# A change to a kernel

A Trainium2 kernel in raw Bass for eight cores. Each change is traced through the code before it is run; then its result is given, and at the end why.

## The inputs

From the reference program:

~~~python
D_MODEL = 1024
BATCH = 4
SEQ = 4096
DEPTH = 2
PLE_DIM = 256
POOL_WINDOWS = (2, 4, 8, 16)
N_POOL_GROUPS = 4
POOL_WIDTH = D_MODEL
POOL_GROUP_DIM = POOL_WIDTH // N_POOL_GROUPS
SGU_WIDTH = D_MODEL
SGU_CHUNK = 128
SGU_GROUPS = 8
SGU_GROUP_DIM = SGU_WIDTH // SGU_GROUPS
N_BRANCH = 2
IN_WIDTH = POOL_WIDTH + 2 * SGU_WIDTH + N_BRANCH * D_MODEL
D_FF = 4 * D_MODEL
EPS = 1e-6
kernel_name = "hybrid_pool_sgu_gated_block"
def setup_inputs(seed: int = 0) -> dict:
    key = jax.random.key(seed)
    ks = jax.random.split(key, 24)
    def nrm(k, shape, scale):
        return jax.random.normal(k, shape, jnp.float32) * scale
    def gain(k, shape):
        return 1.0 + 0.05 * jax.random.normal(k, shape, jnp.float32)
    L, D = DEPTH, D_MODEL
    return {
        "x": nrm(ks[0], (BATCH, SEQ, D), 1.0),
        "p": nrm(ks[1], (DEPTH, BATCH, SEQ, PLE_DIM), 1.0),
        "pre_mix_g": gain(ks[2], (L, D)),
        "w_in": nrm(ks[3], (L, D, IN_WIDTH), D ** -0.5),
        "b_in": nrm(ks[4], (L, IN_WIDTH), 0.02),
        "pool_w": nrm(ks[5], (L, N_POOL_GROUPS, POOL_GROUP_DIM, POOL_GROUP_DIM), POOL_GROUP_DIM ** -0.5),
        "pool_scale": gain(ks[6], (L, POOL_WIDTH)),
        "sgu_ln_g": gain(ks[7], (L, SGU_WIDTH)),
        "sgu_ln_b": nrm(ks[8], (L, SGU_WIDTH), 0.02),
        "sgu_w_s": nrm(ks[9], (L, SGU_GROUPS, SGU_CHUNK, SGU_CHUNK), SGU_CHUNK ** -0.5),
        "sgu_b_s": 1.0 + 0.1 * jax.random.normal(ks[10], (L, SGU_GROUPS, SGU_CHUNK), jnp.float32),
        "w_pa": nrm(ks[11], (L, POOL_WIDTH, D), POOL_WIDTH ** -0.5),
        "w_pb": nrm(ks[12], (L, SGU_WIDTH, D), SGU_WIDTH ** -0.5),
        "w_o": nrm(ks[13], (L, D, D), D ** -0.5),
        "post_mix_g": gain(ks[14], (L, D)),
        "pre_ffn_g": gain(ks[15], (L, D)),
        "w_ff1": nrm(ks[16], (L, D, D_FF), D ** -0.5),
        "w_ff2": nrm(ks[17], (L, D_FF, D), D_FF ** -0.5),
        "post_ffn_g": gain(ks[18], (L, D)),
        "w_ple_gate": nrm(ks[19], (L, D, D), D ** -0.5),
        "w_ple_proj": nrm(ks[20], (L, PLE_DIM, D), PLE_DIM ** -0.5),
        "post_ple_g": gain(ks[21], (L, D)),
    }
~~~

## The kernel

This version passes the check below. Parts that the changes do not touch are left out, as marked.

~~~python
import numpy as np
import concourse.bass as bass
import concourse.mybir as mybir
from contextlib import ExitStack
from concourse.bass_utils import run_bass_kernel_spmd
F32 = mybir.dt.float32
BF16 = mybir.dt.bfloat16
AF = mybir.ActivationFunctionType
ALU = mybir.AluOpType
D = 1024
L = 2
NCORES = 8
OWN = 2048
HALO = 128
NTOK = OWN + HALO
TT = 512
NTILE = 4
NPASS = NTILE // 2 * L
OWN0 = 32
COLS = OWN0 + TT
EPS = 1e-6
NBLK = 36
NCONST = L * 96 + 128 + 80
NWBUF = 4
BLK = 4096
# ... lines 26 to 31 stand in the diff
PRE, MIX, EPSN, FFO, PLE = range(5)
GRP = (1, 2, 4, 4, 1)
class Sig:
    def __init__(self, handle, per, step=1):
        self.h, self.step, self.n = handle, step, 0
        per = per if isinstance(per, (list, tuple)) else [per] * NPASS
# ... lines 38 to 40 left out
    def hit(self, p, i):
        self.n += 1
        assert self.n == self.base[p] + i + 1, (self.n, p, i)
        return self.h
# ... lines 45 to 47 left out
    def hit(self):
        self.n += 1
        return self.h
# ... lines 51 to 55 left out
    def wait_ge(self, sem, value):
        if self.seen.get(sem.name, 0) < value:
            self.seen[sem.name] = value
            self.e.wait_ge(sem, value)
# ... lines 60 to 65 left out
class Span:
    def __init__(self, p, s):
# ... lines 68 to 71 left out
        self.r = (16 if self.halo and self.l == 0 else OWN0, COLS)
        self.pr = (16 if self.halo else OWN0, COLS)
        self.n = self.r[1] - self.r[0]
        self.cbs, self.zcbs, self.pcbs = blocks(*self.r), blocks(*self.zr), blocks(*self.pr)
        self.early = self.st > 0 and self.l == 0
        self.last = self.l == L - 1
# ... lines 78 to 84 stand in the diff
class Stream:
    def __init__(self, sb, s):
        n = "AB"[s]
        self.s = s
        self.xoff = 16 if s == A else 32
        self.X = sb("X" + n, [128, 8, COLS - self.xoff], F32)
        self.off = [(0 if i in (0, 6) else 16) if s == A else 32 for i in range(7)]
        w5 = 8 * (COLS - self.off[5])
        both = sb("U56" + n, [128, w5 + 8 * (COLS - self.off[6])], BF16)
        self.U = [sb("U%d%s" % (i, n), [128, 8 * (COLS - self.off[i])], BF16)[:, :] for i in range(5)]
# ... lines 95 to 98 left out
    def u(self, i, c, a, b):
        w, o = COLS - self.off[i], self.off[i]
        return self.U[i][:, c * w + a - o: c * w + b - o]
    def flat(self, i, b0, n, dt=F32):
        ap = self.U[i][:, b0 // 2: b0 // 2 + n * (2 if dt == F32 else 1)]
        return ap.bitcast(F32) if dt == F32 else ap
    def f(self, units, c, a, b, nch=1):
        i, o = units[c // 4], self.off[units[c // 4]]
        ap = self.U[i].bitcast(F32).rearrange("p (c t) -> p c t", c=4)
        if nch == 1:
            return ap[:, c % 4, a - o: b - o]
        return ap[:, c % 4: c % 4 + nch, a - o: b - o]
    def x(self, c, a, b):
        return self.X[:, c, a - self.xoff: b - self.xoff]
# ... lines 113 to 125 left out
    def zslot(self, n):
        w = COLS - self.zoff
        return self.flat(6, n % self.zslots * w * 4, w)
def view(ap, cbl):
    return ap if len(cbl) == 1 else ap.rearrange("p (b w) -> p b w", b=2)
# ... lines 131 to 136 stand in the diff
    if j == MIX:
        return dc // 2
    return (4 if j == EPSN else 10) + 3 * (dc // 4) + dc % 4 - 1
def build_nc():
    nc = bass.Bass("TRN2", target_bir_lowering=False)
    xT = nc.dram_tensor("xT", [128, 8, NTOK], F32, kind="ExternalInput").ap()
    pT = nc.dram_tensor("pT", [L, 128, 2, NTOK], F32, kind="ExternalInput").ap()
    wst = nc.dram_tensor("wst", [L, NBLK, 128, BLK], F32, kind="ExternalInput").ap()
    cpack_d = nc.dram_tensor("cpack", [128, NCONST], F32, kind="ExternalInput").ap()
    bvbc_d = nc.dram_tensor("bvbc", [128, L * 1024], F32, kind="ExternalInput").ap()
    wsT_d = nc.dram_tensor("wsT", [128, L * 1024], F32, kind="ExternalInput").ap()
# ... lines 148 to 153 stand in the diff
        def sem(name):
            return es.enter_context(nc.semaphore(name))
        def sig(name, per):
            return Sig(sem(name), per)
# ... lines 158 to 166 stand in the diff
        CM = CPACK[:, L * 96:L * 96 + 128]
        PC = CPACK[:, L * 96 + 128:NCONST]
        ONEB = sb("ONEB", [128, 128], BF16)
        EPSC = sb("EPSC", [128, 1], F32)
        EPSD = sb("EPSD", [128, 1], F32)
        TMP = sb("TMP", [128, 3, 528], F32)
# ... lines 173 to 180 left out
        PS = es.enter_context(nc.psum_tensor("PS", [128, 8, 512], F32))
        S = (Stream(sb, A), Stream(sb, B))
# ... lines 183 to 187 left out
        WSF = S[A].flat(2, 0, 1024)
        WSLOW = S[A].flat(2, 6336, 1024, BF16)
        w_in = [Steps(sem("w%d" % i)) for i in range(NWBUF)]
        s_cst, s_xh, s_w0 = sem("cst"), sem("xh"), sem("w0first")
        s_x0 = [[sem("x0%s%d" % (n, d)) for d in range(4)] for n in "AB"]
        s_x1, s_out = [sem("x1A"), sem("x1B")], [sem("outA"), sem("outB")]
        s_early = [[sem("early%s%d" % (n, h)) for h in range(2)] for n in "AB"]
# ... lines 195 to 216 stand in the diff
        dHh, dNmr, dGh = sig("dHh", [9, 0, 0, 0]), sig("dNmr", 1), sig("dGh", [16, 0, 0, 0])
        dStep = Steps(sem("dStep"))
        def cv(l, vi, c):
            col = (l * 8 + vi) * 8 + c
            return CV[:, col:col + 1]
# ... lines 222 to 224 left out
        def ps(key, cbl):
            bks, w = tile[key], cbl[0][1]
            if len(bks) == 1:
# ... lines 228 to 233 stand in the diff
                if of is not None and j == first:
                    return of[B](p, 3)
            if j in (U1, Z1, GA1, GB1):
                return {U1: mU, Z1: mZ, GA1: mGA, GB1: mGB}[j][B](p, 7)
            if j == POOLW:
# ... lines 239 to 246 left out
        def tensor_program(e):
# ... lines 248 to 250 left out
            def banks(n, *ends):
                b = nxt[0] if nxt[0] + n <= 8 else 0
                nxt[0] = (b + n) % 8
                for bk in range(b, b + n):
                    for of in ring[bk]:
                        q.wait_ge(*of)
                    ring[bk] = ends
                return list(range(b, b + n))
            def block(p, j):
                i = BLOCK_AT[p, j]
                q.wait_ge(w_in[i % NWBUF].h, 16 * (i // NWBUF + 1))
                return i % NWBUF
# ... lines 263 to 280 left out
            def side(key, of, s, p, i0, b, rhs, ready, ends, cbl, between=None):
                per = 4 // len(cbl)
                for f0 in range(0, 4, per):
                    for fi in range(f0, f0 + per):
                        tile[key, s, p, i0 + fi] = banks(len(cbl), *ends(i0 + fi))
                    for k in range(8):
                        q.wait_ge(*ready(k))
                        for fi in range(f0, f0 + per):
                            for bk, (c0, w) in zip(tile[key, s, p, i0 + fi], cbl):
                                m = e.matmul(PS[:, bk, 0:w], WB[:, b, k * 512 + fi * 128: k * 512 + (fi + 1) * 128],
                                             rhs(k, c0, c0 + w), start=(k == 0), stop=(k == 7))
                            if k == 7:
# ... lines 293 to 298 stand in the diff
                end = {PRE: aRs[s](p, 0), MIX: aRs[s](p, 2), EPSN: dEp[s](p, 0), FFO: dEp[s](p, 2), PLE: aRs[s](p, 6)}[j]
                bks = tile["S%d" % j, s, p, 0] = banks(len(cbl), end)
                n = 8 // GRP[j]
                for c in range(n):
                    if GRP[j] == 1:
                        q.wait_ge(*aSq[s](p, 8 * j + c))
                    else:
                        q.wait_ge(*dSq[s](p, dsq(j, GRP[j] * (c + 1) - 1)))
                    for bk, (c0, w) in zip(bks, cbl):
                        m = e.matmul(PS[:, bk, 0:w], ONEB[:], S[s].u(1, c, c0, c0 + w), start=(c == 0), stop=(c == n - 1))
                m.then_inc(mS[s].hit(p, j), 1)
            def keep_warm(n):
                bk = banks(1)[0]
                for _ in range(n):
                    e.matmul(PS[:, bk, 0:128], ONEB[:], ONEB[:], start=True, stop=True)
            def mask_totals(p):
                q.wait_ge(*dWs(p, 2))
                for hh in range(2):
                    bk = banks(1, dMask(p, 4 * hh + 3))[0]
# ... lines 318 to 321 left out
            def halo_sums():
                q.wait_ge(*aHalo(0, 0))
                bk = banks(1, aHalo(0, 1))[0]
# ... lines 325 to 328 left out
            def halo_heads():
                q.wait_ge(*aN[A](0, 0))
                bk = banks(1, dGh(0, 14))[0]
# ... lines 332 to 336 left out
            def v_stage(s, p):
# ... lines 338 to 340 left out
                for c in g.chunks:
                    for half in range(2):
                        b = block(p, V0 + half)
                        i = 2 * (c - g.c0) + half
                        bk = banks(1, dVb[s](p, i))[0]
# ... lines 346 to 351 left out
            def sgu_head(s, p, h):
                for c in range(4):
                    q.wait_ge(*aN[s](p, c - SPAN[p][s].c0))
                bk = banks(1, dGa[s](p, h))[0]
                tile["SG", s, p, h] = [bk]
# ... lines 357 to 360 left out
            def fold(p):
                bp = block(p, POOLW)
                q.wait_ge(*dFold(p, 7))
                for half in range(2):
                    bw = block(p, PA0 + half)
                    for g in range(4):
                        for cc in range(2):
                            n = half * 4 + g
                            i = 2 * n + cc
                            bk = banks(1, aFold(p, n) if cc else dFold(p, 8 + n))[0]
# ... lines 371 to 399 left out
            for p in range(NPASS):
# ... lines 401 to 460 left out
                def o_ends(s, j):
                    def ends(i):
# ... lines 463 to 489 left out
                def ff2(s, j):
                    rows("F2", mF2, s, p, j, block(p, FF2 + j), lambda k, c0, c1: S[s].u(2 + k // 8, k % 8, c0, c1),
                         lambda k: dF[s](p, k), o_ends(s, FFO), SPAN[p][s].cbs, [0], 32, 128)
# ... lines 493 to 498 left out
                ff1(B, 2)
                ff1(A, 3, [0, 1])
                sums(B, p, EPSN)
# ... lines 502 to 513 stand in the diff
                    sums(A, p + 1, PRE)
                    mask_totals(p + 1)
            sums(B, NPASS - 1, PLE)
        def scalar_program(e):
            q = Waiter(e)
            def square(s, p, j, dc):
                g, T = SPAN[p][s], S[s]
                a, b = g.pr if j == PRE else g.r
                cbl = blocks(a, a + 1)
                if j == PRE:
                    src = T.x(dc, a, b)
                    if g.early:
                        src = T.f((5, 6), dc, a, b)
# ... lines 527 to 529 left out
                    else:
                        q.wait_ge(*dR[s](p - 1, 8 + dc))
                elif j == EPSN:
                    src = T.x(dc, a, b)
                    q.wait_ge(*dR[s](p, dc // 2))
# ... lines 535 to 540 stand in the diff
                    q.wait_ge(*(mO if j == MIX else mF2)[s](p, dc))
                if GRP[j] == 1:
                    out = T.u(1, dc, a, b)
                elif GRP[j] == 2:
                    out = T.part(2 + dc % 2, a, b)
                    if dc >= 2:
                        q.wait_ge(*dSq[s](p, dsq(j, dc - 1 - dc % 2)))
                else:
                    out = T.part(sq_parts(dc), a, b)
                    if dc >= 3:
                        q.wait_ge(*dSq[s](p, dsq(j, {3: 1, 4: 3, 5: 3, 6: 3, 7: 5}[dc])))
                e.activation(out=view(out, cbl), in_=src, func=AF.Square).then_inc(aSq[s].hit(p, 8 * j + dc), 1)
            def o_copy(s, p, j, oc):
                g = SPAN[p][s]
                q.wait_ge(*(mO if j == MIX else mF2)[s](p, oc))
# ... lines 556 to 561 stand in the diff
                    o_copy(s, p, j, oc)
            def rs_ln(s, p, j):
                g = SPAN[p][s]
# ... lines 565 to 567 left out
                if j == FFO:
                    q.wait_ge(*dEp[s](p, 2))
                    e.activation(out=rb, in_=rb, func=AF.Ln, scale=1.0).then_inc(aRs[s].hit(p, n), 1)
                else:
                    if j == PRE and g.early:
                        q.wait_ge(*dM[s](p - 1, 11))
                    q.wait_ge(*mS[s](p, j))
                    e.activation(out=view(rb, cbl), in_=ps(("S%d" % j, s, p, 0), cbl), func=AF.Ln, bias=EPSC[:, 0:1],
                                 scale=1.0 / D).then_inc(aRs[s].hit(p, n), 1)
# ... lines 577 to 582 left out
            def rsqrt(s, p, j):
                rs_ln(s, p, j)
                rs_exp(s, p, j)
# ... lines 586 to 590 left out
            def u(s, p, *every):
                for i in every:
                    in_chunk("U", mU, aU, AF.Gelu_apprx_tanh, 3, 8, s, p, i)
# ... lines 594 to 600 left out
            def z(s, p, *every):
                g, T = SPAN[p][s], S[s]
# ... lines 603 to 612 left out
            def v(s, p, *every):
                g = SPAN[p][s]
                for i in every:
                    c, half = i // 2 + g.c0, i % 2
# ... lines 617 to 629 left out
            def h_copy(s, p, *every):
                g = SPAN[p][s]
                for dc in every:
                    q.wait_ge(*dR[s](p, dc // 2))
                    e.activation(out=S[s].u(0, dc, *g.r), in_=S[s].x(dc, *g.r), func=AF.Identity,
                                 scale=cv(g.l, V_PREFFN, dc)).then_inc(aH[s].hit(p, dc), 1)
            def x_copy(s, p, *every):
                g = SPAN[p][s]
                for dc in every:
                    q.wait_ge(*dR[s](p, 4 + dc // 2))
                    e.activation(out=S[s].u(2, dc, *g.r), in_=S[s].x(dc, *g.r), func=AF.Copy).then_inc(aX[s].hit(p, dc), 1)
# ... lines 641 to 661 left out
            def squares(s, p, j, *every):
                for dc in every:
                    square(s, p, j, dc)
# ... lines 665 to 685 left out
            for p in range(NPASS):
# ... lines 687 to 798 left out
                squares(B, p, EPSN, 6)
                relu(B, p, 6)
                squares(B, p, EPSN, 7)
                relu(B, p, *range(7, 12))
                relu(A, p, *range(12, 24))
# ... lines 804 to 818 stand in the diff
                squares(A, p, PLE, 0)
                x_copy(B, p, 0)
                gate(A, p, 3)
                squares(A, p, PLE, 1)
                x_copy(B, p, 1, 2)
# ... lines 824 to 865 left out
        def vector_program(e):
            q = Waiter(e)
            def h_norm(s, p, *every):
                g, T = SPAN[p][s], S[s]
                a, b = g.pr
                for dc in every:
                    q.wait_ge(*aRs[s](p, 1))
                    src = T.f((5, 6), dc, a, b) if g.early else T.x(dc, a, b)
                    e.scalar_tensor_tensor(out=T.u(0, dc, a, b), in0=src, scalar=cv(g.l, V_PREMIX, dc), in1=T.rb(a, b),
                                           op0=ALU.mult, op1=ALU.mult).then_inc(dH[s].hit(p, dc), 1)
            def halo_norm():
                q.wait_ge(*aHalo(0, 2))
                for dc in range(8):
                    e.scalar_tensor_tensor(out=HH[:, dc, :], in0=XH[:, dc, :], scalar=cv(0, V_PREMIX, dc), in1=RBH,
                                           op0=ALU.mult, op1=ALU.mult).then_inc(dHh.hit(0, dc), 1)
                q.wait_ge(*dHh(0, 7))
                h3 = S[A].U[0].rearrange("p (c t) -> p c t", c=8)
                e.tensor_copy(out=h3[:, :, 0:16], in_=HH[:, :, 96:112]).then_inc(dHh.hit(0, 8), 1)
            def sgu_mask(p):
                w3 = WSF.rearrange("p (h t) -> p h t", h=8)
                q.wait_ge(*s_ws(p, 0))
# ... lines 887 to 896 stand in the diff
                    q.wait_ge(*mMask(p, h // 4))
                    sl = slice(h * 128, (h + 1) * 128)
                    e.scalar_tensor_tensor(out=BF[:, sl], in0=PS[:, tile["mask", A, p, h // 4][0], h % 4 * 128:h % 4 * 128 + 128],
                                           scalar=cv(p % L, V_LNB, h), in1=BF[:, sl], op0=ALU.mult,
                                           op1=ALU.add).then_inc(dMask.hit(p, h), 1)
            def pool(s, p, *every):
                g, T = SPAN[p][s], S[s]
# ... lines 904 to 906 left out
                for fc in every:
                    zt = T.zslot(8 * p + fc)
                    if not g.halo:
                        if fc >= 4:
                            c = 2 if (8 * p + fc) % T.zslots == 0 else 3
                            q.wait_ge(*aN[s](p, c - g.c0))
# ... lines 913 to 940 left out
            def v_bias(s, p, *every):
                g = SPAN[p][s]
                q.wait_ge(*s_bv(p, 0))
                for i in every:
                    c, half = i // 2 + g.c0, i % 2
# ... lines 946 to 951 left out
            def v_stats(s, p, *every):
                g = SPAN[p][s]
                for i in every:
                    c, half = i // 2 + g.c0, i % 2
# ... lines 956 to 983 left out
                                       in0=PS[:, tile["SG", s, p, h][0], :].rearrange("p (a t) -> p a t", a=4),
# ... lines 985 to 1015 left out
            def fold_copy(p, n):
                half, g = divmod(n, 4)
# ... lines 1018 to 1045 left out
            def o_copy(s, p, j, oc):
                g = SPAN[p][s]
                q.wait_ge(*aSq[s](p, 8 * j + oc))
                e.tensor_scalar(out=view(S[s].f(O_UNITS[j], oc, *g.r), g.cbs), in0=ps(("O" if j == MIX else "F2", s, p, oc), g.cbs),
                                scalar1=cv(g.l, O_GAIN[j], oc), scalar2=None, op0=ALU.mult).then_inc(
                    dO[s].hit(p, (0 if j == MIX else 4) + oc // 2), 1)
            def sq_add(s, p, j, *every):
                g, T = SPAN[p][s], S[s]
                for dc in every:
                    q.wait_ge(*aSq[s](p, 8 * j + dc))
                    if GRP[j] == 2:
                        s0, t, out = T.part(2, *g.r), T.part(3, *g.r), T.u(1, dc // 2, *g.r)
                    else:
                        s0, t = T.part(1, *g.r), T.part(sq_parts(dc), *g.r)
                        out = T.u(1, dc // 4, *g.r) if dc % 4 == 3 else s0
                        if dc % 4 > 1:
                            q.wait_ge(*dSq[s](p, dsq(j, dc - 1)))
                    e.tensor_tensor(out=out, in0=s0, in1=t, op=ALU.add).then_inc(dSq[s].hit(p, dsq(j, dc)), 1)
            def mul(s, p, j, d0):
                g, T = SPAN[p][s], S[s]
# ... lines 1066 to 1071 stand in the diff
                    q.wait_ge(*aO[s](p, n))
                    q.wait_ge(*aRs[s](p, 3 if j == MIX else 5))
                o = T.f(O_UNITS[j], d0, *g.r, 2)
                e.tensor_tensor(out=o, in0=o, in1=T.rb(*g.r).unsqueeze(1).broadcast_to([128, 2, g.n]), op=ALU.mult).then_inc(
                    dM[s].hit(p, {MIX: 0, FFO: 4, PLE: 8}[j] + d0 // 2), 1)
            def add(s, p, j, d0):
                g, T = SPAN[p][s], S[s]
                a, b = g.r
# ... lines 1080 to 1085 stand in the diff
            def add_ple(s, p, *every):
                g, T = SPAN[p][s], S[s]
                for dc in every:
                    q.wait_ge(*dM[s](p, 8 + dc // 2))
# ... lines 1090 to 1095 stand in the diff
                if n == 0:
                    q.wait_ge(*mS[s](p, EPSN))
                    e.tensor_scalar(out=view(rb, g.cbs), in0=ps(("S%d" % EPSN, s, p, 0), g.cbs), scalar1=1.0 / D, scalar2=EPS,
                                    op0=ALU.mult, op1=ALU.add).then_inc(dEp[s].hit(p, 0), 1)
                else:
                    q.wait_ge(*dEp[s](p, 0))
                    e.scalar_tensor_tensor(out=rb, in0=rb, scalar=EPS, in1=rb, op0=ALU.mult, op1=ALU.mult).then_inc(
                        dEp[s].hit(p, 1), 1)
            def ffn_mean(s, p):
                g = SPAN[p][s]
                rb = view(S[s].rb(*g.r), g.cbs)
                q.wait_ge(*dEp[s](p, 1))
                q.wait_ge(*mS[s](p, FFO))
                e.scalar_tensor_tensor(out=rb, in0=ps(("S%d" % FFO, s, p, 0), g.cbs), scalar=1.0 / D, in1=rb, op0=ALU.mult,
                                       op1=ALU.add).then_inc(dEp[s].hit(p, 2), 1)
# ... lines 1111 to 1130 left out
            for p in range(NPASS):
# ... lines 1132 to 1250 left out
                relu_sq(A, p, 13)
                ffn_eps(B, p, 1)
                relu_sq(A, p, *range(14, 24))
# ... lines 1254 to 1278 stand in the diff
                add(B, p, FFO, 0)
                gated(A, p, 0, 1)
                add(B, p, FFO, 2)
                mul(B, p, FFO, 4)
# ... lines 1283 to 1310 left out
        def gpsimd_program(e):
            q = Waiter(e)
            for i, (p, j) in enumerate(STREAM):
                b = i % NWBUF
                g = SPAN[p][A]
                if j == FF1 + 7:
                    for s in (A, B):
                        a = SPAN[p][s].r[0]
                        c0, n = HALO + SPAN[p][s].t * TT - (OWN0 - a), SPAN[p][s].n
                        q.wait_ge(*dT[B](p, 7))
                        e.dma_start(out=PB[s][:, :, 0:n], in_=pT[g.l, :, :, c0:c0 + n]).then_inc(s_p[s].hit(p, 0), 16)
                if i == 0:
                    q.wait_ge(s_x0[A][0], 16)
                    q.wait_ge(s_x0[A][1], 16)
                    e.dma_start(out=WB[:, 0, 0:2048], in_=wst[0, 0, :, 0:2048]).then_inc(s_w0, 16)
                    e.dma_start(out=WB[:, 0, 2048:BLK], in_=wst[0, 0, :, 2048:BLK]).then_inc(w_in[0].h, 16)
# ... lines 1327 to 1330 left out
                elif i < NWBUF:
                    q.wait_ge(s_xh, 16)
                else:
                    p0, j0 = STREAM[i - NWBUF]
# ... lines 1335 to 1343 stand in the diff
        def sync_program(e):
            q = Waiter(e)
            def x_early(s, t):
                c0 = HALO + t * TT
                q.wait_ge(*dR[s](1, 7))
                for h in range(2):
                    o = S[s].off[5 + h]
                    ap = S[s].U[5 + h].bitcast(F32).rearrange("p (c t) -> p c t", c=4)
                    e.dma_start(out=ap[:, :, OWN0 - o: COLS - o], in_=xT[:, 4 * h:4 * h + 4, c0:c0 + TT]).then_inc(
                        s_early[s][h], 16)
            def sgu_load(p):
                l = p % L
                if p:
# ... lines 1357 to 1364 stand in the diff
                    q.wait_ge(*dR[s](p, 8 + dc))
                    e.dma_start(out=outT[:, dc, t * TT:(t + 1) * TT], in_=S[s].x(dc, OWN0, COLS)).then_inc(s_out[s], 16)
            def x_next(s, t):
                T = S[s]
                q.wait_ge(s_out[s], 16 * 8)
                c0 = HALO + t * TT
                e.dma_start(out=T.X[:, :, OWN0 - T.xoff: COLS - T.xoff], in_=xT[:, :, c0:c0 + TT]).then_inc(s_x1[s], 16)
            for d in (0, 2):
                e.dma_start(out=S[A].X[:, 2 * d:2 * d + 2, :], in_=xT[:, 2 * d:2 * d + 2, HALO - 16:HALO + TT]).then_inc(
# ... lines 1374 to 1378 left out
            for d in range(4):
                e.dma_start(out=S[B].X[:, 2 * d:2 * d + 2, :], in_=xT[:, 2 * d:2 * d + 2, HALO + TT:HALO + 2 * TT]).then_inc(
# ... lines 1381 to 1385 left out
            for p in range(NPASS):
                if p < L:
                    for half in range(2):
# ... lines 1389 to 1394 stand in the diff
                    x_early(A, SPAN[p + 1][A].t)
                if more:
                    sgu_load(p + 1)
# ... lines 1398 to 1430 left out
def _build_wstream(inp):
    ws = np.zeros((L, NBLK, 128, BLK), np.float32)
    for l in range(L):
        w_in = inp["w_in"][l]
        order = [1024, 1536, 0, 2048, 2560, 3072, 512, 3584, 4096, 4608]
        for j, c0 in enumerate(order):
# ... lines 1437 to 1446 left out
        for half in range(2):
# ... lines 1448 to 1451 left out
def make_in_maps(inp):
    x, p = inp["x"], inp["p"]
    B, S, _ = x.shape
    wst = _build_wstream(inp)
# ... lines 1456 to 1464 left out
        for gi, c0 in enumerate((0, 1024, 3072, 4096)):
# ... lines 1466 to 1473 left out
        b, half = c // 2, c % 2
# ... lines 1475 to 1495 left out
    B, S, _ = inp["x"].shape
# ... lines 1497 to 1503 left out
        b, half = c // 2, c % 2
# ... lines 1505 to 1507 left out
~~~

## The check

Each version is built for the chip and then run in the instruction-level simulator with its race detector on. The run must end, and the outputs must be finite and agree with the reference within bounds. A version can fail by a data race, a semaphore race, a deadlock, NaN or inf, wrong values, a read of memory that it has not written, or a refusal by the build. The simulator fills memory that was never written with NaN and refuses most reads of bytes that still belong to an earlier tile.

## Change 1, to the kernel above

~~~diff
--- before.py
+++ after.py
@@ -26,6 +26,9 @@
 A, B = 0, 1
 (U0, U1, Z0, V0, V1, GA0, Z1, GA1, GB0, GB1, POOLW, PA0, PA1, PB0, PB1, O0, O1) = range(17)
 FF1, FF2, GATE0, PROJ, GATE1 = 17, 25, 33, 34, 35
+M2, M4, M5, M3, M1, M7, M6 = range(7)
+SLOT0 = NBLK
+SUMS_OF = {M2: 0, M5: 1, M1: 2, M7: 3, M6: 4}
 SHORT_BLKS = (POOLW, PROJ)
 V_PREMIX, V_POSTMIX, V_PREFFN, V_POSTFFN, V_POSTPLE, V_PSCALE, V_LNG, V_LNB = range(8)
 POOL_WINDOWS = (2, 4, 8, 16)
@@ -78,7 +81,11 @@
         self.c0 = -1 if self.halo and self.l == 0 else 0
         self.chunks = list(range(self.c0, 4))
 SPAN = [[Span(p, s) for s in (A, B)] for p in range(NPASS)]
-STREAM = [(p, j) for p in range(NPASS) for j in range(NBLK) if p < L or j != POOLW]
+def block_order(p):
+    if p < L:
+        return list(range(NBLK))
+    return [j for j in range(FF2) if j != POOLW] + [SLOT0 + n for n in range(14)] + list(range(GATE0, NBLK))
+STREAM = [(p, j) for p in range(NPASS) for j in block_order(p)]
 BLOCK_AT = {pj: i for i, pj in enumerate(STREAM)}
 FF1_ORDER = [(s, j * 4 + fi) for js in ((0, 1, 2), (3, 4, 5), (6, 7)) for s in (A, B) for j in js for fi in range(4)]
 FF1_AT = {si: n for n, si in enumerate(FF1_ORDER)}
@@ -131,6 +138,10 @@
 MIX_O, FFO_O, PLE_O = (2, 3), (6, 0), (3, 4)
 O_UNITS = {MIX: MIX_O, FFO: FFO_O, PLE: PLE_O}
 O_GAIN = {MIX: V_POSTMIX, FFO: V_POSTFFN}
+IN_ORDER = tuple(range(8))
+ODD_EVEN, EVEN_ODD = (1, 3, 5, 7, 0, 2, 4, 6), (0, 2, 4, 6, 1, 3, 5, 7)
+def ffo_chunk(s, p, n):
+    return (IN_ORDER if p < L else (ODD_EVEN, EVEN_ODD)[s])[n]
 def sq_parts(dc):
     return (1, 2, 3, 2)[dc % 4]
 def dsq(j, dc):
@@ -148,6 +159,7 @@
     bsbc_d = nc.dram_tensor("bsbc", [128, L * 1024], F32, kind="ExternalInput").ap()
     outT = nc.dram_tensor("outT", [128, 8, OWN], F32, kind="ExternalOutput").ap()
     wfold = nc.dram_tensor("wfold", [L, 2, 128, BLK], BF16, kind="Internal").ap()
+    wsum = nc.dram_tensor("wsum", [L, 5, 2, 128, BLK], BF16, kind="Internal").ap()
     with ExitStack() as es:
         def sb(name, shape, dt):
             return es.enter_context(nc.sbuf_tensor(name, shape, dt))
@@ -158,9 +170,10 @@
         def pair(name, per, per_a=None):
             return Sig(sem(name + "A"), per_a or per), Sig(sem(name + "B"), per)
         WB = sb("WB", [128, NWBUF, BLK], BF16)
-        BF = sb("BF", [128, 1024], F32)
-        WSB = sb("WSB", [128, 1024], BF16)
-        VB = sb("VB", [128, 1024], F32)
+        SG = sb("SG", [128, 2560], F32)
+        BF, VB = SG[:, 0:1024], SG[:, 1024:2048]
+        WSB = SG[:, 2048:2560].bitcast(BF16)
+        OB = SG[:, :].bitcast(BF16).rearrange("p (s c) -> p s c", s=5)
         CPACK = sb("CPACK", [128, NCONST], F32)
         CV = CPACK[:, 0:L * 64]
         BIN = CPACK[:, L * 64:L * 96]
@@ -195,22 +208,27 @@
         s_p = [Sig(sem("pA"), 1, 16), Sig(sem("pB"), 1, 16)]
         s_ws, s_bs, s_bv = (Sig(sem(n), 1, 16) for n in ("ws", "bs", "bv"))
         s_fold = [[sem("fold%d%d" % (l, h)) for h in range(2)] for l in range(L)]
+        s_sum = [sem("sumout%d" % l) for l in range(L)]
         v_halo = [10, 8, 8, 8]
         mU, mZ, mV = pair("mU", 8), pair("mZ", 8), pair("mV", 8, v_halo)
         mGA, mGB, mSG = pair("mGA", 8), pair("mGB", 8), pair("mSG", 8)
         mPA, mPB, mO = pair("mPA", 8), pair("mPB", 8), pair("mO", 8)
-        mF1, mF2, mG, mE = pair("mF1", 32), pair("mF2", 8), pair("mG", 8), pair("mE", 8)
-        mS = pair("mS", 5)
+        mF1, mF2, mG, mE = pair("mF1", 32), pair("mF2", [8, 8, 0, 0]), pair("mG", 8), pair("mE", 8)
+        mS, mW = pair("mS", 5), sig("mW", [0, 0, 28, 28])
         mMask, mFold, mHalo = sig("mMask", 2), sig("mFold", [16, 16, 0, 0]), sig("mHalo", [2, 0, 0, 0])
         aU, aZ, aV = pair("aU", 8), pair("aZ", 8), pair("aV", 8, v_halo)
         aGA, aGB, aN = pair("aGA", 8), pair("aGB", 8), pair("aN", 4, [5, 4, 4, 4])
-        aSq, aO, aR = pair("aSq", 40), pair("aO", 8), pair("aR", 32)
+        aSq, aO, aR = pair("aSq", 40), pair("aO", [8, 8, 4, 4]), pair("aR", 32)
+        aW = sig("aW", [0, 0, 16, 16])
         aH, aX, aG, aRs = pair("aH", 8), pair("aX", 8), pair("aG", 8), pair("aRs", 8)
         aVr, aFold, aHalo = sig("aVr", 2), sig("aFold", [8, 8, 0, 0]), sig("aHalo", [3, 0, 0, 0])
         dH, dP, dT = pair("dH", 8), pair("dP", 8), pair("dT", 8)
         dBn, dGa, dGb = pair("dBn", 4, [5, 4, 4, 4]), pair("dGa", 8), pair("dGb", 8)
         dPA, dPm, dPB = pair("dPA", 8), pair("dPm", 8), pair("dPB", 8)
-        dO, dSq, dF = pair("dO", 8), pair("dSq", 16), pair("dF", 32)
+        dO, dSq, dF = pair("dO", [8, 8, 4, 4]), pair("dSq", 16), pair("dF", 32)
+        dSum, dT4, dT3 = sig("dSum", [8, 8, 0, 0]), sig("dT4", [0, 0, 4, 4]), sig("dT3", [0, 0, 4, 4])
+        dT1, dT7, dT6 = (sig(n, [0, 0, 4, 4]) for n in ("dT1", "dT7", "dT6"))
+        dW = sig("dW", [0, 0, 32, 32])
         dM, dR, dE, dEp = pair("dM", 12), pair("dR", 16), pair("dE", 8), pair("dEp", 3)
         dInit, dVb = sig("dInit", [3, 0, 0, 0]), pair("dVb", 8, v_halo)
         dWs, dMask, dFold = sig("dWs", 3), sig("dMask", 8), sig("dFold", [16, 16, 0, 0])
@@ -228,6 +246,8 @@
                 return PS[:, bks[0], 0:w]
             return PS[:, bks[0]:bks[0] + 2, 0:w]
         def block_free(p, j):
+            if j >= SLOT0:
+                return mW(p, 2 * (j - SLOT0) + 1)
             if j in (V0, V1):
                 return mV[B](p, 7)
             for first, of in ((U0, mU), (Z0, mZ), (Z1, None), (GA0, mGA), (GA1, None), (GB0, mGB)):
@@ -293,6 +313,27 @@
                                 m.then_inc(of[s].hit(p, i0 + fi), 1)
                         if k == 1 and f0 == 0 and between is not None:
                             between()
+            def seven(p, i, rows4=range(4)):
+                for r in rows4:
+                    if i in (M2, M4, M5):
+                        ends = {M2: (aW(p, 2 * r + 1),), M4: (aW(p, 8 + r), dW(p, r)), M5: (aW(p, 12 + r), dW(p, 4 + r))}[i]
+                    else:
+                        ends = (dW(p, {M3: 9 + 2 * r, M1: 17 + 2 * r, M7: 24 + r, M6: 28 + r}[i]),)
+                    b = block(p, SLOT0 + 2 * i + r // 2)
+                    bk = banks(1, *ends)[0]
+                    tile["W", A, p, 4 * i + r] = [bk]
+                    s, c0 = {M2: (A, 0), M4: (A, 16), M5: (B, 16), M3: (B, 0), M1: (A, 0), M7: (A, 16), M6: (B, 0)}[i]
+                    for k in range(16):
+                        if i == M2:
+                            q.wait_ge(*dF[A](p, k))
+                        elif i == M5:
+                            q.wait_ge(*dF[B](p, 16 + k))
+                        else:
+                            q.wait_ge(*{M4: dT4, M3: dT3, M1: dT1, M7: dT7, M6: dT6}[i](p, k // 4))
+                        at = (r % 2) * 2048 + k * 128
+                        m = e.matmul(PS[:, bk, :], WB[:, b, at:at + 128],
+                                     S[s].u(2 + (c0 + k) // 8, (c0 + k) % 8, OWN0, COLS), start=(k == 0), stop=(k == 15))
+                    m.then_inc(mW.hit(p, 4 * i + r), 1)
             def sums(s, p, j):
                 g = SPAN[p][s]
                 cbl = g.pcbs if j == PRE else g.cbs
@@ -502,12 +543,19 @@
                 ff1(A, 3, [2, 3])
                 for s, j in ((A, 4), (A, 5), (B, 3), (B, 4), (B, 5), (A, 6), (A, 7), (B, 6), (B, 7)):
                     ff1(s, j)
-                for s, j in ((A, 0), (A, 1), (B, 0), (B, 1), (A, 2), (A, 3), (A, 4), (B, 2), (B, 3), (B, 4),
-                             (A, 5), (A, 6), (A, 7), (B, 5)):
-                    ff2(s, j)
-                sums(A, p, FFO)
-                ff2(B, 6)
-                ff2(B, 7)
+                if p < L:
+                    for s, j in ((A, 0), (A, 1), (B, 0), (B, 1), (A, 2), (A, 3), (A, 4), (B, 2), (B, 3), (B, 4),
+                                 (A, 5), (A, 6), (A, 7), (B, 5)):
+                        ff2(s, j)
+                    sums(A, p, FFO)
+                    ff2(B, 6)
+                    ff2(B, 7)
+                else:
+                    for i in (M2, M4, M5, M3, M1, M7):
+                        seven(p, i)
+                    seven(p, M6, [0])
+                    sums(A, p, FFO)
+                    seven(p, M6, [1, 2, 3])
                 ple(A, p, lambda: sums(B, p, FFO))
                 ple(B, p, lambda: sums(A, p, PLE))
                 if p + 1 < NPASS:
@@ -535,6 +583,9 @@
                 elif j == PLE:
                     src = T.f(PLE_O, dc, a, b)
                     q.wait_ge(*dE[s](p, dc))
+                elif j == FFO and p >= L:
+                    src = T.f(FFO_O, ffo_chunk(s, p, dc), a, b)
+                    q.wait_ge(*dW(p, ((dc, 20 + dc), (8 + 2 * dc, 24 + dc))[s][dc // 4]))
                 else:
                     cbl = g.cbs
                     src = ps(("O" if j == MIX else "F2", s, p, dc), cbl)
@@ -556,6 +607,16 @@
                 e.activation(out=view(S[s].f(O_UNITS[j], oc, *g.r), g.cbs), in_=ps(("O" if j == MIX else "F2", s, p, oc), g.cbs),
                              func=AF.Identity, scale=cv(g.l, O_GAIN[j], oc)).then_inc(
                     aO[s].hit(p, (0 if j == MIX else 4) + oc // 2), 1)
+            def part_copy(p, i, r):
+                q.wait_ge(*mW(p, 4 * i + r))
+                src = ps(("W", A, p, 4 * i + r), [(0, TT)])
+                if i == M2:
+                    e.activation(out=S[A].f(FFO_O, 2 * r + 1, OWN0, COLS), in_=src, func=AF.Copy).then_inc(aW.hit(p, 2 * r), 1)
+                    e.activation(out=S[B].f(FFO_O, 2 * r + 1, OWN0, COLS), in_=src, func=AF.Copy, scale=-1.0).then_inc(
+                        aW.hit(p, 2 * r + 1), 1)
+                else:
+                    s, n = ((A, 8) if i == M4 else (B, 12))
+                    e.activation(out=S[s].f(FFO_O, 2 * r, OWN0, COLS), in_=src, func=AF.Copy).then_inc(aW.hit(p, n + r), 1)
             def o_chunk(s, p, j, oc):
                 square(s, p, j, oc)
                 if oc % 2:
@@ -804,15 +865,36 @@
                 relu(B, p, *range(12, 24))
                 relu(A, p, *range(24, 32))
                 relu(B, p, *range(24, 32))
-                for s, oc in ((A, 0), (A, 1), (B, 0), (B, 1), (A, 2), (A, 3), (A, 4), (B, 2), (B, 3), (B, 4),
-                              (A, 5), (A, 6), (A, 7)):
-                    o_chunk(s, p, FFO, oc)
-                rsqrt(A, p, FFO)
-                o_chunk(B, p, FFO, 5)
-                x_copy(A, p, 0, 1, 2, 3)
-                o_chunk(B, p, FFO, 6)
-                x_copy(A, p, 4, 5, 6, 7)
-                o_chunk(B, p, FFO, 7)
+                if p < L:
+                    for s, oc in ((A, 0), (A, 1), (B, 0), (B, 1), (A, 2), (A, 3), (A, 4), (B, 2), (B, 3), (B, 4),
+                                  (A, 5), (A, 6), (A, 7)):
+                        o_chunk(s, p, FFO, oc)
+                    rsqrt(A, p, FFO)
+                    o_chunk(B, p, FFO, 5)
+                    x_copy(A, p, 0, 1, 2, 3)
+                    o_chunk(B, p, FFO, 6)
+                    x_copy(A, p, 4, 5, 6, 7)
+                    o_chunk(B, p, FFO, 7)
+                else:
+                    for r in range(4):
+                        part_copy(p, M2, r)
+                    part_copy(p, M4, 0)
+                    for r in (1, 2, 3):
+                        part_copy(p, M4, r)
+                        squares(A, p, FFO, r - 1)
+                    squares(A, p, FFO, 3)
+                    for r in range(4):
+                        part_copy(p, M5, r)
+                    squares(B, p, FFO, 0, 1, 2, 3)
+                    squares(A, p, FFO, 4, 5, 6, 7)
+                    squares(B, p, FFO, 4)
+                    rsqrt(A, p, FFO)
+                    squares(B, p, FFO, 5)
+                    x_copy(A, p, 0, 1, 2)
+                    squares(B, p, FFO, 6)
+                    x_copy(A, p, 3, 4, 5)
+                    squares(B, p, FFO, 7)
+                    x_copy(A, p, 6, 7)
                 rsqrt(B, p, FFO)
                 sigmoid_table()
                 gate(A, p, 0, 1, 2)
@@ -887,10 +969,10 @@
                 e.tensor_tensor(out=w3, in0=w3, in1=CM.unsqueeze(1).broadcast_to([128, 8, 128]),
                                 op=ALU.mult).then_inc(dWs.hit(p, 0), 1)
                 q.wait_ge(*dWs(p, 0))
-                e.tensor_copy(out=WSB[:], in_=WSF).then_inc(dWs.hit(p, 1), 1)
+                e.tensor_copy(out=WSB, in_=WSF).then_inc(dWs.hit(p, 1), 1)
             def sgu_low(p):
                 q.wait_ge(*dWs(p, 1))
-                e.tensor_tensor(out=WSLOW, in0=WSF, in1=WSB[:], op=ALU.subtract).then_inc(dWs.hit(p, 2), 1)
+                e.tensor_tensor(out=WSLOW, in0=WSF, in1=WSB, op=ALU.subtract).then_inc(dWs.hit(p, 2), 1)
             def sgu_bias(p, *every):
                 q.wait_ge(*s_bs(p, 0))
                 for h in every:
@@ -1066,6 +1148,8 @@
                 if j == PLE:
                     q.wait_ge(*dE[s](p, d0 + 1))
                     q.wait_ge(*aRs[s](p, 7))
+                elif j == FFO and p >= L:
+                    q.wait_ge(*aRs[s](p, 5))
                 else:
                     n = (0 if j == MIX else 4) + d0 // 2
                     q.wait_ge(*dO[s](p, n))
@@ -1080,6 +1164,12 @@
                 if p == 2 and j == MIX:
                     q.wait_ge(s_x1[s], 16)
                 q.wait_ge(*dM[s](p, (0 if j == MIX else 4) + d0 // 2))
+                if j == FFO and p >= L:
+                    for dc in (d0, d0 + 1):
+                        m = e.scalar_tensor_tensor(out=T.x(dc, a, b), in0=T.f(FFO_O, dc, a, b), scalar=cv(g.l, V_POSTFFN, dc),
+                                                   in1=T.x(dc, a, b), op0=ALU.mult, op1=ALU.add)
+                    m.then_inc(dR[s].hit(p, 4 + d0 // 2), 1)
+                    return
                 xv = T.X[:, d0:d0 + 2, a - T.xoff: b - T.xoff]
                 e.tensor_tensor(out=xv, in0=xv, in1=T.f(O_UNITS[j], d0, a, b, 2), op=ALU.add).then_inc(
                     dR[s].hit(p, (0 if j == MIX else 4) + d0 // 2), 1)
@@ -1090,6 +1180,71 @@
                     xv = T.x(dc, *g.r)
                     e.scalar_tensor_tensor(out=xv, in0=T.f(PLE_O, dc, *g.r), scalar=cv(g.l, V_POSTPLE, dc), in1=xv,
                                            op0=ALU.mult, op1=ALU.add).then_inc(dR[s].hit(p, 8 + dc), 1)
+            def hidden(s, c0):
+                return S[s].U[2 + c0 // 8].rearrange("p (c t) -> p c t", c=8)[:, c0 % 8:c0 % 8 + 4, OWN0 - S[s].off[2]:COLS - S[s].off[2]]
+            def t4(p, n):
+                q.wait_ge(*dF[A](p, 16 + 4 * n + 3))
+                t = hidden(A, 16 + 4 * n)
+                e.tensor_tensor(out=t, in0=t, in1=hidden(A, 4 * n), op=ALU.subtract).then_inc(dT4.hit(p, n), 1)
+            def t3(p, n):
+                q.wait_ge(*dF[B](p, 16 + 4 * n + 3))
+                t = hidden(B, 4 * n)
+                e.tensor_tensor(out=t, in0=t, in1=hidden(B, 16 + 4 * n), op=ALU.subtract).then_inc(dT3.hit(p, n), 1)
+            def t1(p, n):
+                q.wait_ge(*mW(p, 4 * M2 + 3))
+                q.wait_ge(*dT4(p, n))
+                t = hidden(A, 4 * n)
+                e.tensor_tensor(out=t, in0=t, in1=hidden(B, 16 + 4 * n), op=ALU.add).then_inc(dT1.hit(p, n), 1)
+            def t7(p, n):
+                q.wait_ge(*mW(p, 4 * M4 + 3))
+                q.wait_ge(*dT1(p, n))
+                t = hidden(A, 16 + 4 * n)
+                e.tensor_tensor(out=t, in0=t, in1=hidden(A, 4 * n), op=ALU.add).then_inc(dT7.hit(p, n), 1)
+            def t6(p, n):
+                q.wait_ge(*mW(p, 4 * M3 + 3))
+                t = hidden(B, 4 * n)
+                e.tensor_tensor(out=t, in0=t, in1=hidden(A, 4 * n), op=ALU.add).then_inc(dT6.hit(p, n), 1)
+            def part_add(p, i, r):
+                q.wait_ge(*mW(p, 4 * i + r))
+                src = ps(("W", A, p, 4 * i + r), [(0, TT)])
+                a0, a1 = (S[A].f(FFO_O, 2 * r + h, OWN0, COLS) for h in range(2))
+                b0, b1 = (S[B].f(FFO_O, 2 * r + h, OWN0, COLS) for h in range(2))
+                if i == M4:
+                    q.wait_ge(*aW(p, 2 * r))
+                    e.tensor_tensor(out=a1, in0=a1, in1=src, op=ALU.add).then_inc(dW.hit(p, r), 1)
+                elif i == M5:
+                    q.wait_ge(*aW(p, 8 + r))
+                    e.tensor_tensor(out=a0, in0=a0, in1=src, op=ALU.subtract).then_inc(dW.hit(p, 4 + r), 1)
+                elif i == M3:
+                    q.wait_ge(*aW(p, 12 + r))
+                    e.tensor_tensor(out=b0, in0=b0, in1=src, op=ALU.add).then_inc(dW.hit(p, 8 + 2 * r), 1)
+                    e.tensor_tensor(out=b1, in0=b1, in1=src, op=ALU.add).then_inc(dW.hit(p, 9 + 2 * r), 1)
+                elif i == M1:
+                    q.wait_ge(*dW(p, 9 + 2 * r))
+                    e.tensor_tensor(out=a0, in0=a0, in1=src, op=ALU.add).then_inc(dW.hit(p, 16 + 2 * r), 1)
+                    e.tensor_tensor(out=b1, in0=b1, in1=src, op=ALU.add).then_inc(dW.hit(p, 17 + 2 * r), 1)
+                elif i == M7:
+                    q.wait_ge(*dW(p, 16 + 2 * r))
+                    e.tensor_tensor(out=a0, in0=a0, in1=src, op=ALU.add).then_inc(dW.hit(p, 24 + r), 1)
+                else:
+                    q.wait_ge(*dW(p, 17 + 2 * r))
+                    e.tensor_tensor(out=b1, in0=b1, in1=src, op=ALU.add).then_inc(dW.hit(p, 28 + r), 1)
+            def weight_sums(p, *every):
+                for n in every:
+                    r, at = n // 2, n % 2 * 1024
+                    if n:
+                        q.wait_ge(s_sum[p], 16 * n)
+                    for j in (FF2 + 2 * r, FF2 + 2 * r + 1):
+                        i = BLOCK_AT[p, j]
+                        q.wait_ge(w_in[i % NWBUF].h, 16 * (i // NWBUF + 1))
+                    u, v = (BLOCK_AT[p, FF2 + 2 * r + h] % NWBUF for h in range(2))
+                    a11, a12 = WB[:, u, at:at + 1024], WB[:, u, 2048 + at:3072 + at]
+                    a21, a22 = WB[:, v, at:at + 1024], WB[:, v, 2048 + at:3072 + at]
+                    e.tensor_tensor(out=OB[:, SUMS_OF[M2], :], in0=a21, in1=a22, op=ALU.add)
+                    e.tensor_tensor(out=OB[:, SUMS_OF[M5], :], in0=a11, in1=a12, op=ALU.add)
+                    e.tensor_tensor(out=OB[:, SUMS_OF[M1], :], in0=a11, in1=a22, op=ALU.add)
+                    e.tensor_tensor(out=OB[:, SUMS_OF[M7], :], in0=a12, in1=a22, op=ALU.subtract)
+                    e.tensor_tensor(out=OB[:, SUMS_OF[M6], :], in0=a21, in1=a11, op=ALU.subtract).then_inc(dSum.hit(p, n), 1)
             def ffn_eps(s, p, n):
                 g = SPAN[p][s]
                 rb = S[s].rb(*g.r)
@@ -1254,25 +1409,76 @@
                 relu_sq(B, p, *range(12, 24))
                 relu_sq(A, p, *range(24, 32))
                 relu_sq(B, p, *range(24, 32))
-                for s, oc in ((A, 0), (A, 1), (B, 0), (B, 1), (A, 2), (A, 3), (A, 4), (B, 2), (B, 3), (B, 4),
-                              (A, 5), (A, 6), (A, 7)):
-                    if oc % 2 == 0:
-                        o_copy(s, p, FFO, oc)
-                    if oc % 4:
-                        sq_add(s, p, FFO, oc)
-                ffn_mean(A, p)
-                mul(A, p, FFO, 0)
-                mul(A, p, FFO, 2)
-                add(A, p, FFO, 0)
-                sq_add(B, p, FFO, 5)
-                add(A, p, FFO, 2)
-                mul(A, p, FFO, 4)
-                mul(A, p, FFO, 6)
-                add(A, p, FFO, 4)
-                add(A, p, FFO, 6)
-                o_copy(B, p, FFO, 6)
-                sq_add(B, p, FFO, 6)
-                sq_add(B, p, FFO, 7)
+                if p < L:
+                    weight_sums(p, 0)
+                    ahead = {(A, 0): 1, (B, 0): 2, (B, 1): 3, (A, 4): 4, (B, 2): 5, (A, 5): 6, (A, 6): 7}
+                    for s, oc in ((A, 0), (A, 1), (B, 0), (B, 1), (A, 2), (A, 3), (A, 4), (B, 2), (B, 3), (B, 4),
+                                  (A, 5), (A, 6), (A, 7)):
+                        if oc % 2 == 0:
+                            o_copy(s, p, FFO, oc)
+                        if oc % 4:
+                            sq_add(s, p, FFO, oc)
+                        if (s, oc) in ahead:
+                            weight_sums(p, ahead[s, oc])
+                    ffn_mean(A, p)
+                    mul(A, p, FFO, 0)
+                    mul(A, p, FFO, 2)
+                    add(A, p, FFO, 0)
+                    sq_add(B, p, FFO, 5)
+                    add(A, p, FFO, 2)
+                    mul(A, p, FFO, 4)
+                    mul(A, p, FFO, 6)
+                    add(A, p, FFO, 4)
+                    add(A, p, FFO, 6)
+                    o_copy(B, p, FFO, 6)
+                    sq_add(B, p, FFO, 6)
+                    sq_add(B, p, FFO, 7)
+                else:
+                    for n in range(4):
+                        t4(p, n)
+                    for n in range(4):
+                        t3(p, n)
+                    for n in range(4):
+                        t1(p, n)
+                    for r in range(4):
+                        part_add(p, M4, r)
+                        if r > 1:
+                            sq_add(A, p, FFO, r - 1)
+                    for n in range(4):
+                        t7(p, n)
+                    sq_add(A, p, FFO, 3)
+                    for r in range(4):
+                        part_add(p, M5, r)
+                    for r in range(4):
+                        part_add(p, M3, r)
+                        if r > 1:
+                            sq_add(B, p, FFO, r - 1)
+                    for n in range(4):
+                        t6(p, n)
+                    sq_add(B, p, FFO, 3)
+                    for r in range(4):
+                        part_add(p, M1, r)
+                    for r in range(4):
+                        part_add(p, M7, r)
+                        if r > 1:
+                            sq_add(A, p, FFO, 4 + r - 1)
+                    sq_add(A, p, FFO, 7)
+                    part_add(p, M6, 0)
+                    ffn_mean(A, p)
+                    part_add(p, M6, 1)
+                    mul(A, p, FFO, 0)
+                    add(A, p, FFO, 0)
+                    sq_add(B, p, FFO, 5)
+                    mul(A, p, FFO, 2)
+                    add(A, p, FFO, 2)
+                    part_add(p, M6, 2)
+                    mul(A, p, FFO, 4)
+                    add(A, p, FFO, 4)
+                    sq_add(B, p, FFO, 6)
+                    mul(A, p, FFO, 6)
+                    add(A, p, FFO, 6)
+                    part_add(p, M6, 3)
+                    sq_add(B, p, FFO, 7)
                 ffn_mean(B, p)
                 mul(B, p, FFO, 0)
                 mul(B, p, FFO, 2)
@@ -1335,9 +1541,20 @@
                     q.wait_ge(*block_free(p0, j0))
                     if p0 < L and j0 in (PA0, PA1):
                         q.wait_ge(s_fold[p0][j0 - PA0], 16)
+                    if p0 < L and FF2 <= j0 < GATE0:
+                        q.wait_ge(*dSum(p0, 2 * ((j0 - FF2) // 2) + 1))
                 if p >= L and j in (PA0, PA1):
                     q.wait_ge(s_fold[g.l][j - PA0], 16)
                     e.dma_start(out=WB[:, b, :], in_=wfold[g.l, j - PA0]).then_inc(w_in[b].h, 16)
+                elif j >= SLOT0:
+                    i7, half = divmod(j - SLOT0, 2)
+                    if i7 in SUMS_OF:
+                        q.wait_ge(s_sum[g.l], 16 * 8)
+                        e.dma_start(out=WB[:, b, :], in_=wsum[g.l, SUMS_OF[i7], half]).then_inc(w_in[b].h, 16)
+                    else:
+                        f, at = FF2 + 4 * half + (i7 == M4), 2048 * (i7 == M4)
+                        e.dma_start(out=WB[:, b, :].rearrange("p (r c) -> p r c", r=2),
+                                    in_=wst[g.l, f:f + 3:2, :, at:at + 2048].rearrange("r p c -> p r c")).then_inc(w_in[b].h, 16)
                 else:
                     n = 2048 if j in SHORT_BLKS else BLK
                     e.dma_start(out=WB[:, b, 0:n], in_=wst[g.l, j, :, 0:n]).then_inc(w_in[b].h, 16)
@@ -1357,8 +1574,8 @@
                     q.wait_ge(*mG[A](p - 1, 7))
                     q.wait_ge(*dGa[B](p - 1, 7))
                 e.dma_start(out=WSF, in_=wsT_d[:, l * 1024:(l + 1) * 1024]).then_inc(s_ws.hit(p, 0), 16)
-                e.dma_start(out=BF[:], in_=bsbc_d[:, l * 1024:(l + 1) * 1024]).then_inc(s_bs.hit(p, 0), 16)
-                e.dma_start(out=VB[:], in_=bvbc_d[:, l * 1024:(l + 1) * 1024]).then_inc(s_bv.hit(p, 0), 16)
+                e.dma_start(out=BF, in_=bsbc_d[:, l * 1024:(l + 1) * 1024]).then_inc(s_bs.hit(p, 0), 16)
+                e.dma_start(out=VB, in_=bvbc_d[:, l * 1024:(l + 1) * 1024]).then_inc(s_bv.hit(p, 0), 16)
             def store(s, p):
                 t = SPAN[p][s].t
                 for dc in range(8):
@@ -1389,6 +1606,11 @@
                         q.wait_ge(*dFold(p, 8 + half * 4 + 3))
                         q.wait_ge(*aFold(p, half * 4 + 3))
                         e.dma_start(out=wfold[p, half], in_=WB[:, BLOCK_AT[p, PA0 + half] % NWBUF, :]).then_inc(s_fold[p][half], 16)
+                    for n in range(8):
+                        q.wait_ge(*dSum(p, n))
+                        at = n // 2 % 2 * 2048 + n % 2 * 1024
+                        e.dma_start(out=wsum[p, :, n // 4, :, at:at + 1024].rearrange("s p c -> p s c"), in_=OB).then_inc(s_sum[p], 16)
+                    q.wait_ge(s_sum[p], 16 * 8)
                 last = SPAN[p][A].last
                 more = p + 1 < NPASS
                 if last and more:
~~~

### Trace

1. Hunks in order.
 - Constants: M indices, `SLOT0=36`, `SUMS_OF`.
 - `block_order`: p>=2 replaces FF2 (8 blocks) by 14 slots.
 - `ffo_chunk`: chunk order for squares.
 - DRAM `wsum`.
 - `SG` [128,2560] F32 holds BF, VB, WSB, and OB over all of them.
 - Semaphores `s_sum`, mW, aW, dSum, dT*, dW; mF2, aO, dO shrunk for p>=2.
 - `block_free` for slots.
 - PE `seven`; ACT `part_copy` and squares from SBUF; DVE t4..t6, `part_add`, `weight_sums`; `mul`/`add` branches.
 - gpsimd slot loads and dSum waits; sync `wsum` stores.

2. Algebra. Stream A is the first hidden column and B the second; even output chunks are row 1 and odd ones row 2. t4 gives A21-A11, t3 B12-B22, t1 B11+B22, t7 (B21-B11)+(B11+B22)=B21+B22, t6 (B12-B22)+(B11+B22)=B11+B12. These are Strassen's operands. The sums a21+a22, a11+a12, a11+a22, a12-a22, a21-a11 match M2, M5, M1, M7, M6. Outputs: a1=M2+M4, a0=M4-M5+M1+M7, b0=M5+M3, b1=-M2+M3+M1+M6. The values are correct, with some extra bf16 rounding.

3. Weight layout. `weight_sums` n=0: r=0, columns 0:1024 and 2048:3072 of FF2+0 and FF2+1. n=3: r=1, at=1024, stored at 2048+1024 of half 0. n=7: half 1, at 3072. `seven` reads `(r % 2) * 2048 + k * 128` in slot 2i+r//2, which agrees. The raw loads for M3 and M4 take `f:f+3:2`, which are blocks FF2+4*half(+1) and two further, at 0 or 2048. The fp32 to bf16 cast is issued from gpsimd, as the Trainium skill requires for a casting DMA.

4. Overlay. SG is 10240 bytes, equal to 4096+2048+4096, so there is no growth. Can OB overwrite live BF, VB or WSB? Their use precedes FF1 in pass p, and DVE has waited for later PE work. The next load follows `q.wait_ge(s_sum[p], 16 * 8)` on sync before `sgu_load(p + 1)`. Between groups DVE waits `s_sum[p], 16 * n` with exactly n stores issued, so no partial count can satisfy it. Closed.

5. Slots for p<2. FF2+4 replaces FF2+0 after mF2[B] 0 and dSum 1. `weight_sums` 0 and 1 run around (A,0) and need only FF2+0 and FF2+1. Groups 4 and 5 need FF2+4 and FF2+5, freed by mF2[B] 0, 1 and dSum 1. Groups 6 and 7 need FF2+7, freed by mF2[B] 3 and dSum 3; PE issues B3 before A5, after which group 6 stands. No cycle.

6. Slots for p>=2. `block_free` gives mW index 2(2i+half)+1 = 4i+2*half+1, the last row of that half. For slot 13 it is 27. Good.

7. Hit order. aW: M2 0..7, M4 8..11, M5 12..15, which is ACT's order. dW: M4 0..3, M5 4..7, M3 8..15, M1 16..23, M7 24..27, M6 28..31, which is DVE's order. mW runs 0..27, with M6 split around `sums(A)`. aSq and dSq rise in sequence for both streams. The asserts hold.

8. Hidden overwrites. t1 writes A 0..15 after mW of M2 row 3, and t7 writes A 16..31 after M4 row 3. t6 writes B 0..15 after M3 row 3; its read of t1's result is covered by t7's dT1 waits, made earlier on the same engine. M2's copies into B's U0 follow all FF1 matmuls, because PE matmuls complete in program order. Other uses of U6 stand in left-out lines.

9. Deadlock trial at p=2. ACT: M2 copies, M4 copy 0, M4 copy 1, then square A0 on dW 0. DVE's M4 add 0 needs aW 0, already made. Square A3 needs dSq of 1; DVE runs `sq_add(A,1)` after add 2. Middle: squares B 0..3 need dW 8, 10, 12, 14, and DVE's `sq_add(B,1)` comes after M3 add 2. Last: square B7 needs dW 31; DVE reaches M6 add 3 after add(A,6), and x_copy 3..5 needs only dR up to add(A,4). No cycle.

10. PSUM ring. M2's bank ends on `aW(p, 2 * r + 1)`. M4's ends on both `aW(p, 8 + r)` and `dW(p, r)`, M5's on both `aW(p, 12 + r)` and `dW(p, 4 + r)`. PE therefore never overwrites early. But each such bank has readers on two engines: are those two ordered?

11. M4, row 0. ACT: `q.wait_ge(*mW(p, 4 * i + r))`, value index 4, then an activation reading `ps(("W", A, p, 4))`, incrementing aW 8. DVE: the same mW index 4, then `q.wait_ge(*aW(p, 2 * r))`, which is aW 0, an M2 copy long finished, then `tensor_tensor` with `in1=src`, the same full bank on 128 partitions. DVE does not wait for aW 8, and ACT does not wait for dW 0 before this copy. Both can be released by one matmul's increment and read 512 columns of one bank together.

12. M4 row 1: ACT waits mW 5; DVE waits mW 5 and aW 2. Nothing orders that pair either. In row 3 ACT's last dW wait is square A1's dW 1, which does not cover dW 3. M5 row 0: DVE waits mW 8 and aW 8, while ACT's M5 copy increments aW 12; again no edge. M2 is read by ACT alone, and M3, M1, M7, M6 by DVE alone.

13. Does a pair of reads matter? The Trainium skill's PSUM page says ScalarE and VectorE reading the same bank and quadrant at once raises `PSUM_COLLISION`, reads against reads included, with wrong data; the hardware does not arbitrate. In the replaced FF2 path the DVE `o_copy` waits on `aSq[s](p, 8 * j + oc)`, ACT's square over the same bank, before reading. That path is ordered; the new M4 and M5 path has no such wait.

14. Weighing. Algebra, layout, slots, counters and overlay close. The one open place is M4 and M5 at p=2 and p=3, where ACT and DVE read one bank on a common release with no edge between them. Whether the detector reports read against read is the remaining doubt. The forecast is a PSUM bank conflict, met first at M4 row 0 of pass 2.

Verdict before the run: it fails with a data race (chance of passing: 36 in 100).

### Result

The version failed with a data race.

~~~text
PsumBankConflict: PSUM bank conflict (core 0): DVE READ(PS) and the earlier Activation READ(PS) both use PSUM bank 1, partitions 0-31, and nothing orders them: the earlier instruction is Activation instruction #900 and engine DVE is only synchronized with Activation instructions through #892.
Prior Instruction I-14623 : ACT Activation out=[dt.float32@U56A_set+2144:[[4288, 128], [1, 512]]] in=[dt.float32@PS_set+512:[[4096, 128], [1, 512]], 0, 1, 0] func=ActivationFunctionType.Copy  update:S[aW]++1
Current Instruction I-18414 : DVE TensorTensor out=[dt.float32@U56A_set+2688:[[4288, 128], [1, 512]]] in=[dt.float32@U56A_set+2688:[[4288, 128], [1, 512]], dt.float32@PS_set+512:[[4096, 128], [1, 512]]] op=AluOpType.add  update:S[dW]++1
~~~

## Trying a fix

Steps 11 and 12 found this: Activation I-14623 copies M4 row 0 to U56A_set+2144 (chunk 0), and DVE I-18414 adds it at +2688 (chunk 1), both from bank 1. DVE must wait for the copy's own count, aW 8 + r; M5's twin needs 12 + r.

~~~diff
--- before.py
+++ after.py
@@ -1211,8 +1211,8 @@
                 b0, b1 = (S[B].f(FFO_O, 2 * r + h, OWN0, COLS) for h in range(2))
                 if i == M4:
-                    q.wait_ge(*aW(p, 2 * r))
+                    q.wait_ge(*aW(p, 8 + r))
                     e.tensor_tensor(out=a1, in0=a1, in1=src, op=ALU.add).then_inc(dW.hit(p, r), 1)
                 elif i == M5:
-                    q.wait_ge(*aW(p, 8 + r))
+                    q.wait_ge(*aW(p, 12 + r))
                     e.tensor_tensor(out=a0, in0=a0, in1=src, op=ALU.subtract).then_inc(dW.hit(p, 4 + r), 1)
                 elif i == M3:
~~~

Each DVE add now follows the Activation copy of the same bank, and the higher aW count still covers the earlier copies. No count changes. The new risk is a cycle: before M4 copy r, Activation needs at most dW r - 2, and M5's copies need square A3, whose dW 3 and dSq come before M5's adds, so none forms. Left are a later hidden fault in passes 2 and 3 and the extra bf16 rounding of the sums. Chance of passing: 82 in 100.

The patched version passed the check.

The run confirms the ordered pairs in the simulator; the patched version was not run on a chip. The patch cures the fault: both waits name the copy that reads the bank. It gives up only the overlap of the two reads and keeps the seven products. M5's hunk was not tested alone. The forecast's "Each DVE add" holds for M4 and M5; M3, M1, M7 and M6 have no Activation copy, and M2 has Activation copies but no DVE add.

## Why change 1 failed

The deciding rule is on the Trainium skill's PSUM page and in the message: two engines may not touch one bank and quadrant together, reads against reads included.

Before the change, DVE's wait on `aSq` in its `o_copy` put its read of an `O` or `F2` bank behind Activation's square.

A chip would be harmed whenever the two reads overlap in time: by that page it mostly returns wrong data to colliding readers.

The trace in hindsight. Steps 10 to 13 decided it: 10 found two readers per bank, 11 showed that neither waits for the other, and 13 supplied the read-against-read rule.

Step 2 has one false item: "t4 gives A21-A11". `t4` subtracts hidden chunks 4n from 16 + 4n of stream A, so it is B21-B11 in the trace's own notation; A21-A11 is M6's weight sum.

Step 5's "mF2[B]" releases rest on left-out lines of `block_free`; step 8 left other uses of U6 open.

The result settles step 14's doubt: the detector does report two reads. The same gap at M5, named in step 12, was not reached by the message; the patched version orders it too.

To carry over. When a change makes two engines access one PSUM bank in the same quadrant, reads included, check that a wait or a chain of waits puts one access after the other's completion. A wait that covers only the matmul or an earlier result does not order two readers.
